# A change to a kernel

A Trainium2 kernel in raw Bass. Each change is traced through the code before it is run; then its result is given, and at the end why.

## The inputs

From the reference program:

~~~python
D_MODEL = 1024
BATCH = 1
SEQ = 256
DEPTH = 1
HEAD_DIM = 64
RWKV_HEADS = 6
RWKV_W = RWKV_HEADS * HEAD_DIM
D_DECAY_LORA = 64
D_AAA_LORA = 64
D_GATE_LORA = 128
RWKV_SPLITS = (RWKV_W, RWKV_W, RWKV_W, D_DECAY_LORA, D_AAA_LORA, D_GATE_LORA)
RWKV_COLS = sum(RWKV_SPLITS)
GN_EPS = 64e-5
NSA_Q_HEADS = 6
NSA_KV_GROUPS = 2
NSA_Q_PER_KV = NSA_Q_HEADS // NSA_KV_GROUPS
NSA_W = NSA_Q_HEADS * HEAD_DIM
NSA_KV_W = NSA_KV_GROUPS * HEAD_DIM
NSA_N_BRANCH = 3
NSA_SPLITS = (NSA_W,) + (NSA_KV_W,) * 6 + (NSA_Q_HEADS * NSA_N_BRANCH,)
NSA_COLS = sum(NSA_SPLITS)
CMP_LEN = 32
CMP_STRIDE = 16
CMP_HIDDEN = 128
SEL_LEN = 64
SEL_TOPK = 16
WINDOW = 512
Q_BLOCK = 64
FORCED_BONUS = 1e3
NEG_INF = -1e30
S5_GROUPS = 16
S5_CH = 16
S5_W = S5_GROUPS * S5_CH
S5_STATE = 64
DT_MIN = 0.001
DT_MAX = 0.1
D_MIX = RWKV_W + NSA_W + S5_W
N_IN = RWKV_COLS + NSA_COLS + S5_W
D_FF = 2816
CONV_W = 3
PLE_DIM = 256
NORM_EPS = 1e-6
DEPTH_2 = 2
N_POOL_LAYERS = DEPTH_2 // 2
ATTN_BLOCK = 128
def setup_inputs(seed=0):
    out = dict(first_inputs(seed))
    for name, value in second_inputs(seed + 1).items():
        if name != "x":
            out[name + "_2"] = value
    return out
def setup_inputs(seed=0):
    import zlib
    import numpy as np
    out = dict(_drawn_inputs(seed))
    spreads = {}
    factors = {'post_mix_norm': 3.738,
     'pre_ffn_norm': 3.498,
     'post_ffn_norm': 4.765,
     'rw_k_k': 7.73,
     'rw_k_a': 4.228,
     'rw_gn_w': 4.828,
     'rw_gn_b': 4.522,
     'cmp_pe_k': 64.0,
     'cmp_pe_v': 8.0,
     's5_lam_re': 64.0,
     's5_lam_im': 25.6,
     's5_log_dt': 26.544,
     's5_b_re': 36.896,
     's5_b_im': 35.752,
     's5_c_re': 36.808,
     's5_c_im': 36.28,
     'conv_b': 3.578,
     'ple_norm': 8.0,
     'ada_b_2': 3.27,
     'norm1_g_2': 7.089,
     'norm2_g_2': 4.892,
     'pool_scale_2': 3.654,
     'kv_norm_g_2': 8.0,
     'kv_ada_b_2': 8.0,
     'ffn_conv_b_2': 8.0}
    for name, (base, spread) in spreads.items():
        noise = np.random.default_rng([zlib.crc32(name.encode()), seed]).standard_normal(out[name].shape)
        drawn = base * np.exp(spread * noise) if base else spread * noise
        out[name] = __import__('jax').numpy.asarray(drawn.astype(out[name].dtype))
    for name, factor in factors.items():
        out[name] = (out[name] * factor).astype(out[name].dtype)
    return out
~~~

## The kernel

This version passes the check below. Parts that the changes do not touch are left out, as marked.

~~~python
import itertools
import math
from contextlib import ExitStack
import concourse.bass as bass
from concourse import mybir
F32 = mybir.dt.float32
F32R = mybir.dt.float32r
ALU = mybir.AluOpType
ACT = mybir.ActivationFunctionType
AX = mybir.AxisListType
P = 128
T = 256
D = 1024
KT = D // P
FF = 2816
FT = FF // P
HD = 64
BANKS = 8
SLOTS = 6
SLOT = 2048
# ... lines 21 to 54 left out
def two_block_kernel(nc, a, out):
    ctx = ExitStack()
    with ctx:
# ... lines 58 to 86 left out
        block3 = sb("block3", 3)
        block2 = sb("block2", 2)
        row_ok = sb("row_ok", 2)
        par = sb("par", 6 * P + 8)
        dt_rows = sb("dt_rows", 2)
        dt_wide = sb("dt_wide", P)
        drv = sb("drv", 32)
        cond = sb("cond", KT)
        first_gain = sb("first_gain", KT)
        gain_rows = sb("gain_rows", P, KT)
        mod = sb("mod", 112)
        gsc = sb("gsc", 40)
        pT = shaped(sb("pT", 2 * T), 2, T)
        h = shaped(sb("h", KT * T), KT, T)
        rs = sb("rs", 16)
        gn_small = shaped(sb("gn_small", 24), 2, 3, 2, 2)
        HN, ARENA0, ARENA = SLOTS * SLOT, SLOTS * SLOT + 2 * KT * T, 27520
        def place(name, off, dtype, *dims):
            with ExitStack() as brief:
                if off:
                    brief.enter_context(nc.sbuf_tensor(name + "_offset", [P, off], F32))
                flat = brief.enter_context(nc.sbuf_tensor(name, [P, math.prod(dims)], dtype))
            return shaped(flat, *dims)
# ... lines 110 to 117 stand in the diff
            n = math.prod(dims)
            assert off + n <= ARENA, (off, dims)
            flat = arena[:, off:off + n]
            return flat if len(dims) == 1 else shaped(flat, *dims)
        def parts(name, off, *dims):
            assert off + math.prod(dims) <= ARENA
            return place(name, ARENA0 + off, F32R, *dims)
        banks = ctx.enter_context(nc.psum_tensor("banks", [P, BANKS, 512], F32))
        xtok = at(0, 2, D)
        stage = at(2048, 6, P)
        ptok = at(2816, 2, T)
        zs = at(0, RW_TILES, T)
        kcs = at(2816, 4, T)
        kd = at(3840, 4, T)
        qT = at(4864, 3, T)
        vtok = at(5632, 2, T)
        gate = at(6144, 2, 18)
        uT = at(6208, 2, T)
        lora_w = at(6720, 384)
        g2_w = at(7104, 384)
        cw2 = at(7488, 3, HD)
        M0 = 7680
        tabC, tabS = at(M0, 8, T), at(M0 + 2048, 8, T)
# ... lines 141 to 158 left out
        otok = at(M0 + 14480, 2, 384)
        chid = at(NB, P)
        hid = at(NB + 768, 2, 32)
        kcT = at(NB + 896, 2, NCMP)
        vbd = at(NB + 928, 2, 3, HD)
        csc = at(NB + 1312, 2, 6, 32)
        cst = at(NB + 1696, 2, 4, 6)
        nst = at(NB + 1744, 4, 4, 2)
        cpt = (at(M0 + 14032, 2, P), at(NB + P, 2, P))
        hidv = at(M0 + 14288, 2, 3, 32)
        W = [at(M0 + 768 * i, 3, T) for i in range(12)]
        TM = [[at(M0 + 768 * i, 2, 3, P) for i in range(6)] + [at(M0 + 15360 + 768 * i, 2, 3, P) for i in range(3)],
              [at(o, 2, 3, P) for o in (2816, 3584, 4352, 5664, 6432, M0 + 17664, M0 + 18432)] +
              [place("hn_a", HN, F32, 2, 3, P), place("hn_b", HN + KT * T, F32, 2, 3, P)]]
        KEEP = [[at(M0 + 12288 + 768 * i, 2, 3, P) for i in range(4)],
                [TM[0][4], TM[0][5], TM[1][7], at(768, 2, 3, P)]]
        tok4 = [at(M0 + 9216, 4, 3, P), at(5664, 4, 3, P)]
        AM = [at(M0 + 10752, 3, 2, P), place("am_1", HN + KT * T, F32, 3, 2, P)]
        AU = [at(M0 + 11520, 3, 2, P), at(1536, 3, 2, P)]
        EB, HB = at(M0, 4, 3, P), at(M0 + 1536, 4, 3, P)
        ST = at(2816, 7, 3, P)
        Pend = at(5632, 3, 8)
        assert M0 + 17664 <= ARENA
# ... lines 182 to 189 stand in the diff
        assert 13312 + FT * T <= HI0
        ct = at(5632, 2, 2, T)
        eT = at(8192, KT, T)
        eb, sqb, yb = at(6656, KT, T), at(8704, KT, T), at(10752, KT, T)
        pu = at(10240, KT, T)
        pv = at(12288, 2, D)
        dk, dv, dq = at(0, 2, 6, T), at(3072, 2, 2, 3, T), at(6144, 2, 6, T)
        late_sums = at(0, 512)
        dsc = [shaped(late[:, 6 * T:9 * T], 2, 3 * P), at(9216, 2, 6 * P)]
        dpt = [(at(18808, 3, P), shaped(late[:, 9 * T:9 * T + 3 * P], 3, P)), (at(10752, 6, P), at(11520, 6, P))]
        attn = at(12288, KT, T)
        dst = at(14336, 4, 3, 2)
        hn2 = at(14400, KT, T)
        hn2_lo, hn2_hi = parts("hn2_lo", 14400, KT, T), parts("hn2_hi", 16448, KT, T)
        assert 18496 + 39 * KT <= 18808 and 18808 + 3 * P <= HI0
        late_pad = at(18496, KT, 39)
        outt = at(0, 2, D)
        dint = at(12288, 2, T)
        wide_sb = at(12800, T)
        def rows(x, pat, **k):
            return x.rearrange(pat, **k)
        vecs = [("pre_mix", rows(a["pre_mix_norm"], "l (j p) -> (l j) p", p=P)),
                ("post_mix", rows(a["post_mix_norm"], "l (j p) -> (l j) p", p=P)),
# ... lines 213 to 256 left out
        def kmaj(w, c0, c1, k0=0, k1=KT):
            return w.rearrange("(k p) n -> p k n", p=P)[:, k0:k1, c0:c1]
# ... lines 259 to 293 left out
        for f in range(3):
# ... lines 295 to 298 left out
            for m in range(4):
                for i in range(3):
                    chunk_src["down", f, m, i] = k256(ffn_down[f], m, 8 * i, min(8 * i + 8, FT))
# ... lines 302 to 320 left out
        psum_ready = sem("psum_ready")
# ... lines 322 to 334 left out
        def given_back(job):
# ... lines 336 to 347 left out
            if job[0] == "uu" and job[1] > 0:
                return sem("act_split"), FT * job[1] + job[2] + 1
# ... lines 350 to 356 left out
        def half_no(x, f, j):
            return 2 * (FT - 2) * (f - 1) + 4 * (j // 2 - 1) + 2 * x + j % 2 + 1
# ... lines 359 to 375 left out
        conv_base = [0, 2 * FT, 3 * FT]
# ... lines 377 to 387 left out
        def _(pe):
# ... lines 389 to 458 left out
                    n, m = src.shape[0], src.shape[1]
                    last = nc.tensor.transpose(b[0:m, off:off + n], src, ident[0:n, 0:n])
                    off += n
                close(last)
            def tile(job, key, c0, rhs, part=0, kts=KT, m=P, first=None, n=T):
                b = opened(job)
                w = chunk(key)[part]
                for k in range(kts):
                    if first:
                        first(k)
                    l = w[:, k, c0:c0 + m]
                    last = mm(b[0:m, 0:n], l, rhs[:, k, :], start=(k == 0), stop=(k == kts - 1))
                close(last)
            def three_passes(o, w, x, start, stop):
                (w_lo, w_hi), (x_lo, x_hi) = w, x
                mm(o, w_hi, x_hi, start=start, stop=False)
                mm(o, w_hi, x_lo, start=False, stop=False)
                return mm(o, w_lo, x_hi, start=False, stop=stop)
            def two_passes(b, w, pair, high, start, stop):
                w_lo, w_hi = w
                mm(b, w_hi, pair, start=start, stop=False, skip_group_check=True)
                return mm(b[:, T:2 * T], w_lo, high, start=False, stop=stop, skip_group_check=True)
            def paired_tile(job, key, c0):
# ... lines 482 to 488 stand in the diff
                b = opened(job)
                w = chunk(key)
                for k in range(KT):
                    last = three_passes(b[0:m, 0:T], [v[:, k, c0:c0 + m] for v in w], [v[:, k, :] for v in x],
                                        k == 0, k == KT - 1)
                close(last)
            def split_rows(job, outs, key, x):
                b = opened(job)
                w = chunk(key)
                for cols_, cut in outs:
                    for k in range(KT):
                        last = three_passes(b[:, cols_], [v[:, k, cut] for v in x], [v[:, k, :] for v in w],
                                            k == 0, k == KT - 1)
                close(last)
            def steadied(o, n):
                for _ in range(n):
                    mm(o[:, 0:T], steady[:, :], steady[:, :].unsqueeze(1).broadcast_to([P, 2, P]))
            def first_tiles(rnd, jobs, x, ks=tuple(range(KT)), ms=None, norm=None, idle=0):
                low, high = x
                todo = []
                if norm is not None:
                    b_ms = opened(("ms", norm[0]))
                for job, key, c0 in jobs:
                    b = opened(job)[:, 0:T]
                    todo.append((b, [v[:, :, c0:c0 + P] for v in chunk(key)]))
                steadied(todo[0][0], idle)
                for n, k in enumerate(ks):
                    pe.wait_ge(sem("x_high"), KT * (rnd + 1) + n + 1)
                    for b, (w_lo, w_hi) in todo:
                        mm(b, w_hi[:, k, :], high[:, k, :], start=(n == 0), stop=False)
                        mm(b, w_lo[:, k, :], high[:, k, :], start=False, stop=False)
                for t, (b, (_, w_hi)) in enumerate(todo):
                    for n, k in enumerate(ks):
                        if t == 0:
                            pe.wait_ge(sem("x_split"), KT * (rnd + 1) + n + 1)
                        if t == 0 and n == KT - 1 and norm is not None:
                            mean_square_of(norm[0], b_ms, norm[1], (0,))
                        if t == len(todo) - 1 and n == KT - 1 and ms is not None:
                            gathered(ms)
                        last = mm(b, w_hi[:, k, :], low[:, k, :], start=False, stop=(n == KT - 1))
                    close(last, 2 if ms is not None and t == len(todo) - 1 else 1)
# ... lines 530 to 556 left out
            def projection(rnd, name, key, x, ms=None, ks=tuple(range(KT)), idle=0):
                tiles = [((name, m), (key, m // 2), 128 * (m % 2)) for m in range(8)]
                first_tiles(rnd, tiles[:4], x, ks, ms[0] if ms else None, idle=idle)
                for t in tiles[4:7]:
                    split_tile(*t, x)
                if ms is None:
                    split_tile(*tiles[7], x)
                    return
                last_tile(tiles[7][0], tiles[7][1], x, ms)
# ... lines 566 to 583 left out
            def ada(n=1):
                for _ in range(n):
                    if ada_left:
# ... lines 587 to 589 left out
                        first, final = i == group[0], i == group[-1]
                        if first:
# ... lines 592 to 596 left out
                        for k in range(KT):
# ... lines 598 to 602 left out
                            last = mm(banks[q:q + 32, ADA_BANK, :], x, w[:, k % 4, :],
                                      start=(first and k < 4), stop=(final and k >= 4), tile_position=(0, q),
# ... lines 605 to 628 left out
            xz = (hn_lo, hn_hi)
            zt = [(("rw", i) if i < 11 else ("q", i - 11), ("in", i // 2), 128 * (i % 2)) for i in range(14)]
            todo = []
            for job, key, c0 in zt[:2]:
                b = opened(job)[:, 0:T]
                todo.append((b, [v[:, :, c0:c0 + P] for v in chunk(key)]))
            for k in range(KT):
                pe.wait_ge(sem("x_high"), k + 1)
                for b, (_, w_hi) in todo:
                    mm(b, w_hi[:, k, :], hn_hi[:, k, :], start=(k == 0), stop=False)
            for k in range(KT):
                pe.wait_ge(sem("x_split"), k + 1)
                for b, (_, w_hi) in todo:
                    mm(b, w_hi[:, k, :], hn_lo[:, k, :], start=False, stop=False)
# ... lines 643 to 717 left out
            def compressed_scores():
# ... lines 719 to 721 left out
                for s in range(2):
                    halves = [opened(("cs", s, x)) for x in range(2)]
                    for i in range(3):
                        for x, b in enumerate(halves):
# ... lines 726 to 832 left out
            def gram(name, s):
                lw, rw = {"N": (7, 6), "L": (6, 7), "MT": (8, 6), "Rb": (7, 9), "Rk": (8, 9)}[name]
                cut = slice(s * P, s * P + P)
                halves = [(opened((name, s, p)), slice(64 * p, 64 * p + 64)) for p in range(2)]
                for c in range(3):
                    for b, q in halves:
# ... lines 839 to 999 left out
            for c, b in enumerate(gw_banks):
                for s in range(2):
                    for p in range(2):
                        last = mm(b[p * HD:p * HD + HD, s * P:s * P + P],
                                  gn_small[:, 1, c, s, p:p + 1].broadcast_to([P, HD]), ident[:, :])
                close(last)
            def spread_kept(i):
                kept = [held_back() for _ in range(4)]
                for x in range(3):
                    numbered(("xs", i, x), kept[x])
                numbered(("wd", i), kept[3])
                pe.wait_ge(sem("rs_small"), NORM_ORDER.index(i) + 1)
                for s in range(2):
                    last = mm(banks[:, kept[3], s * P:s * P + P], rs_of(i)[:, 2 + s:3 + s].broadcast_to([P, P]), ident[:, :])
                close(last, 4)
                return kept
            projection(0, "out", "out", (hn_lo, hn_hi), (1, sqb), (3, 4, 5, 6, 7, 0, 1, 2))
            ple(2)
            kept = spread_kept(1)
            down_used = [0]
            def last_turn(s, k):
                pe.wait_ge(sem("h_gained"), k + 1)
                o = P * (k % 4)
# ... lines 1023 to 1028 stand in the diff
                first_tiles(first, tiles[:begin], (hn_lo, hn_hi), norm=None if f else (2, sqb), idle=8 if f else 0)
                if f == 0:
                    for bank in kept:
                        held.remove(bank)
                    turn_of[0] = kept[0]
                    spread(2, False)
                    ada_columns()
                for t in tiles[begin:]:
                    if f:
                        paired_tile(*t)
                    else:
                        split_tile(*t, (hn_lo, hn_hi))
                for m in range(4):
                    if f == 0 and m == 2:
                        b = opened(("ms", 4))
                        pe.wait_ge(sem("eb_sum"), 1)
                        for s in range(2):
                            last = mm(b[:, s:s + 1], hn[:, 0, s * P:s * P + P], ones_mean[:, 0:1], start=(s == 0),
                                      skip_group_check=True)
                        close(last)
                    if f == 0 and m == 3:
                        spread(4, False)
                    if m == 0:
                        gathered(ms[0])
                    outs = [opened(("down", f, 2 * m + i)) for i in range(2)]
                    if m == 3:
                        current_job = current[0]
                        b_ms = opened(("ms", ms[0]))
                        current[0] = current_job
                    for c in range(3):
                        key = ("down", f, m, c)
                        w = chunk(key)
                        n = chunk_src[key][0].shape[1]
                        for i in range(2):
                            for k in range(n):
                                t = 8 * c + k
                                if m == 0 and i == 0:
# ... lines 1066 to 1072 stand in the diff
                                                        t == 0, t == FT - 1)
                            if c == 2:
                                close(last, 2 if m == i == 0 else 1)
                        if f == 2 and (m, c) == (3, 1):
                            current_job = current[0]
                            for x in range(2):
                                for s in range(2):
                                    last_banks[s, x] = opened(("fin", s, x))
                            current[0] = current_job
                            for k in (0, 1, 2, 4, 5):
                                for s in range(2):
                                    last_turn(s, k)
                        if c < 2:
                            last.then_inc(sem("down_used"), 1)
                            down_used[0] += 1
                            chunk_used[key] = (sem("down_used"), down_used[0])
                            used_at[key] = job_no["down", f, 2 * m] - 0.5
                if f < 2:
                    mean_square_of(ms[0], b_ms, ms[1], (0, 6, 7))
                    spread(ms[0])
                else:
                    mean_square_of(ms[0], b_ms, ms[1], (0, 6))
                    for s in range(2):
                        last_turn(s, 6)
# ... lines 1097 to 1102 left out
            ffn(0, 1, (3, sqb))
            projection(2, "pg", "pleg", (hn_lo, hn_hi), (5, sqb), idle=13)
# ... lines 1105 to 1125 left out
            tiles = [(("pi", m), ("pin", m // 2), 128 * (m % 2)) for m in range(8)]
            first_tiles(3, tiles[:4], (hn_lo, hn_hi), idle=9)
            split_tile(*tiles[4], (hn_lo, hn_hi))
            pe.wait_ge(sem("bands_ready"), 1)
            grouped(0)
            split_tile(*tiles[5], (hn_lo, hn_hi))
            grouped(1)
            pooled(0)
            split_tile(*tiles[6], (hn_lo, hn_hi))
            pooled(1)
            grouped(2)
            split_tile(*tiles[7], (hn_lo, hn_hi))
# ... lines 1138 to 1142 left out
            def keys(c, br, i):
                key, off = (("kv", 4 * br), 128 * i) if c == 0 else (("kv", 4 * br + c, i), 0)
                split_tile(("dk", c, br, i), key, off, (hn_lo, hn_hi))
# ... lines 1146 to 1148 left out
            def values(c, br, s):
                b = opened(("dv", c, br, s))
                w = chunk(("kv", 12 + 4 * br + c))
                for k in range(KT):
                    last = three_passes(b[:, 0:T], [v[:, k, s * P:s * P + P] for v in (hn_lo, hn_hi)],
# ... lines 1154 to 1215 left out
            first_tiles(6, [(("dk", 0, br, i), ("kv", 4 * br), 128 * i) for br in range(2) for i in range(2)],
                        (hn_lo, hn_hi), idle=8)
# ... lines 1218 to 1228 left out
            def out_passes(m, bank, ks):
                w = chunk(("do", m // 2))
                cut = slice(128 * (m % 2), 128 * (m % 2) + 128)
                for k in ks:
                    last = three_passes(banks[:, bank, 0:T], [v[:, k, cut] for v in w], (hn_lo[:, k, :], hn_hi[:, k, :]),
# ... lines 1234 to 1237 left out
                pe.wait_ge(sem("x_high"), KT * 9 + 6)
# ... lines 1239 to 1262 left out
            pe.wait_ge(sem("x_high"), KT * 10)
# ... lines 1264 to 1268 left out
            split_tile(("dw", 6), ("do", 3), 0, (hn_lo, hn_hi))
            last_tile(("dw", 7), ("do", 3), (hn_lo, hn_hi), (8, hn2))
# ... lines 1271 to 1325 left out
        def _(pool):
# ... lines 1327 to 1448 left out
            def attention_low(ks):
                for k in ks:
                    pool.wait_ge(sem("x_high"), KT * 9 + k + 1)
                    led.emit(g.tensor_tensor(hn_lo[:, k, :], attn[:, k, :], hn_hi[:, k, :].bitcast(F32), ALU.subtract),
# ... lines 1453 to 1456 left out
            for k in range(1, KT):
                pool.wait_ge(sem("squares"), square_base[2] + k + 1)
                led.emit(g.tensor_tensor(sqb[:, 0, :], sqb[:, 0, :], sqb[:, k, :], ALU.add),
# ... lines 1460 to 1463 left out
            for n, (l, sc, gn) in enumerate(((0, 1, cols("norm1", 8)), (0, 4, cols("norm2", 8)), (2, 1, cols("kv_norm", 8)),
                                             (1, 1, cols("norm1", 8, 8)))):
                c0 = 48 * l + 8 * sc
                led.emit(g.tensor_scalar(gsc[:, 8 * n:8 * n + 8], mod[:, c0:c0 + 8], 1.0, None, ALU.add))
# ... lines 1468 to 1479 left out
        def _(dve):
# ... lines 1481 to 1520 left out
                dve.wait_ge(sem("x_high"), KT + n + 1)
# ... lines 1522 to 1557 left out
                        dve.wait_ge(sem("x_high"), KT * (rnd + 1) + k + 1)
# ... lines 1559 to 1579 left out
            scaled_parts(0, lambda k: first_gain[:, k:k + 1], -1, hn_hi, hn_lo, sem("x_scaled"),
# ... lines 1581 to 1887 left out
            for k in range(3, 8):
                low_part(k - 3, hn_lo[:, k, :], hn[:, k, :], hn_hi[:, k, :])
# ... lines 1890 to 1947 left out
                stt(gw[c], gw[c], col("gn_b", c), W[11][:, c, :], ADD, ADD)
            settle()
            for c in range(3):
                tt(gw[c], gw[c], W[10][:, c, :], MUL, sem("mix_rw"))
            for c in range(3):
                low_part(5 + c, hn_lo[:, c, :], gw[c], hn_hi[:, c, :])
            def add_normed_split(i, gain, y, rnd, high, low, next_gain=None):
                wide, x = norm_scale(i)
                scaled = []
                for k in range(KT + 2):
                    if k < KT:
                        if k >= 3:
                            dve.wait_ge(sem("x_split"), KT * (rnd + 1) + k - 2)
                        stt(x[k % 3], y[:, k, :], col(gain, k), wide, MUL, MUL)
                        scaled.append(led.count["dve_own"])
                    if 1 <= k <= KT:
                        own_done(scaled[k - 1])
                        tt(x[(k - 1) % 3], h[:, k - 1, :], x[(k - 1) % 3], ADD, sem("h_ready"))
                    if k >= 2:
                        dve.wait_ge(sem("h_copied"), KT * (rnd - 1) + k - 1)
                        if next_gain is None:
                            tt(low[:, k - 2, :], x[(k - 2) % 3], high[:, k - 2, :].bitcast(F32), SUB, sem("x_split"))
                        else:
# ... lines 1971 to 1976 stand in the diff
                    return bank_of(("ug", f, j))[:, T:2 * T] if f == 0 else bank_of(("uu", f, j))[:, 0:T]
                def joined(x, j):
                    b = take((("ug", "uu")[x], f, j))
                    dve.wait_ge(sem("half_copied"), half_no(x, f, j))
                    tt(b[:, 0:T], b[:, T:2 * T], ct[:, j % 2, 1, :], ADD, sem("half_joined"))
                def product(j):
                    u = j % 2
                    if f and j > 1:
                        joined(1, j)
                        settle()
                    dve.wait_ge(sem("gate_act"), FT * f + j + 1)
                    if f:
                        take(("uu", f, j))
                    else:
                        placed(("uu", f, j))
                    other, y = ct[:, u, 1 if f == 0 else 0, :], in_psum(j)
                    tt(act_hi[:, j, :], other, y, MUL)
                    tt(y, other, y, MUL, sem("act_ready"))
                def act_low(j):
                    dve.wait_ge(sem("act_ready"), FT * f + j + 1)
                    tt(act_lo[:, j, :], in_psum(j), act_hi[:, j, :].bitcast(F32), SUB, sem("act_split"))
                def convolved(x, j, between=None):
                    nm = ("ug", "uu")[x]
# ... lines 2000 to 2018 left out
                for j in range(0, FT, 2):
# ... lines 2020 to 2031 left out
                act_low(FT - 1)
# ... lines 2033 to 2041 left out
            def modulated(i, n, rnd, low, high, shift, **k):
                return scaled_parts(i, lambda k: gsc[:, 8 * n + k:8 * n + k + 1], rnd, high, low, sem("x_scaled"), shift, **k)
            for k in range(1, 6):
                add_square(1, k, sqb)
            add_normed_split(1, "post_mix", yb, 1, hn_hi, hn_lo, "pre_ffn")
# ... lines 2047 to 2068 left out
            for k in range(1, 6):
                add_square(3, k, sqb)
            add_normed_split(3, "post_ffn", yb, 2, hn_hi, hn_lo)
# ... lines 2072 to 2074 left out
            for m in range(KT + 1):
# ... lines 2076 to 2083 left out
                    stt(h[:, m - 1, :], g, 0.5, h[:, m - 1, :], MUL, ADD, sem("h_ready"))
                if m >= 4:
                    add_square(5, m - 3, sqb)
            dve.wait_ge(sem("gains"), 4)
            modulated(5, 0, 3, hn_lo, hn_hi, 0)
            def grouped(gq):
                b = take(("pv", gq, 1))
                copy(pv[:, 1, gq * T:gq * T + T], b[:, 0:T], *freed(("pv", gq, 1)))
            def pooled(m):
                dve.wait_ge(sem("pp_scaled"), m + 1)
                low_part(32 + m, eT_lo[:, m, :], bank_of(("pp", m))[:, T:2 * T], eT_hi[:, m, :])
            grouped(0)
            grouped(1)
            for m in range(4):
                pooled(m)
            grouped(2)
            pooled(4)
            pooled(5)
            grouped(3)
            pooled(6)
            pooled(7)
            for m in range(8):
                b = take(("po", m))
                stt(h[:, m, :], b[:, 0:T], mc(0, 2, m), h[:, m, :], MUL, ADD, *freed(("po", m)))
                if 2 <= m <= 6:
                    add_square(6, m - 1, hn)
            settle()
            modulated(6, 1, 5, hn_lo, hn_hi, 24)
            ffn(1)
            settle()
            wide, _ = modulated(7, 2, 6, hn_lo, hn_hi, 96)
            dve.wait_ge(sem("x_split"), KT * 8)
            modulated(7, 3, 7, hn2_lo, hn2_hi, 48, slots=(wide, second_slots))
            slopes48 = dilated_slopes(48)
            def dil_bias(i):
                hp, s = i // 2, i % 2
                nk = P * (s + 1)
                if i >= 2:
                    dve.wait_ge(psum_ready, job_no["dp", i - 2, 1, s] + 1)
                for job, brs in (("da", (0, 1)), ("db", (2,))) if s else (("da", (0, 1, 2)),):
                    for x in range(2):
                        b = take((job, i, x))
                        for n, br in enumerate(brs):
                            stt(dsc[s][:, x, br * nk:br * nk + nk], bdist[:, br, s, 0:nk],
                                -float(slopes48[16 * br + 2 * hp + x]), b[:, n * nk:n * nk + nk], MUL, ADD,
                                *(freed((job, i, x)) if br == brs[-1] else (None, None)))
                settle()
                led.emit(v.tensor_reduce(dst[:, i % 4, 0, :], dsc[s], AX.X, ALU.max, negate=True), sem("dil_max"))
            def dil_inverse(i):
                s = i % 2
                dve.wait_ge(sem("dil_probs"), 2 * i + 2)
                rec(dst[:, i % 4, 2, :], dst[:, i % 4, 1, :], sem("dil_rec"))
            def dil_parts(i):
                if i % 2:
# ... lines 2138 to 2145 left out
                y = attn[:, i // 2, s * P:s * P + P]
                copy(y, b[:, P:2 * P])
                settle()
                tt(y, b[:, 0:P], y, MUL, *freed(("dy", i)))
            led.emit(v.memset(late_pad, 0.0))
            settle()
            ts(late_pad[:, :, 7], cond[:, :], 0.5, MUL, signal=sem("pad_ready"))
            dil_bias(0)
            dil_inverse(0)
            for i in range(16):
                if i < 15:
                    dil_bias(i + 1)
                if i > 0:
                    dil_out(i - 1)
                dil_parts(i)
                if i < 15:
                    dil_inverse(i + 1)
            dil_out(15)
            for m in (6, 7):
                low_part(64 + m, hn_lo[:, m, :], attn[:, m, :], hn_hi[:, m, :])
            for m in range(8):
                b = take(("dw", m))
                stt(h[:, m, :], b[:, 0:T], mc(1, 2, m), h[:, m, :], MUL, ADD, *freed(("dw", m)))
                for k in {5: (1, 2, 3, 4), 6: (5,)}.get(m, ()):
                    add_square(8, k, hn2)
            settle()
            modulated(8, 4, 9, hn_lo, hn_hi, 72)
            ffn(2)
            settle()
            placed(("ms", 9))
            rec(rs_of(9)[:, 2:4], rs_of(9)[:, 0:2], sem("rs_small"))
            settle()
            for x in range(2):
                b = take(("fin", 0, x))
                ts(outt[:, 0, 512 * x:512 * x + 512], b, rs_of(9)[:, 2:3], MUL, signal=freed(("fin", 0, x))[0],
                   value=freed(("fin", 0, x))[1])
        @block.scalar
        def _(act_):
            led = Ledger(act_, sem("act_own"))
            take0 = taker(act_)
            sum_jobs = [("adas", False), ("adas", True)]
            settle = led.settle
            def af(o, x, func=ACT.Identity, signal=None, value=None, **k):
                led.emit(nc.scalar.activation(o, x, func, **k), signal, value)
            def sums_before(job):
                while sum_jobs and job_no[sum_jobs[0]] < job_no[job]:
                    aj = sum_jobs.pop(0)
                    af(late_sums if aj[1] else sums, take0(aj), ACT.Identity, *freed(aj))
            split_order = sorted(split_no, key=split_no.get)
            chunk_order = sorted(chunk_no, key=chunk_no.get)
            high_done = [0]
            def reach(job, limit=99):
                sums_before(job)
# ... lines 2199 to 2225 left out
                af(x_hi, x, ACT.Identity, sem("x_high"), **k)
# ... lines 2227 to 2415 left out
            def ple(m):
                b = take0(("pl", m))
                af(eb[:, m, :], b[:, 0:T], ACT.Identity, *freed(("pl", m)))
            for c in range(3):
                af(zs[:, 3 + c, :], take0(("gm", c))[:, 0:T], ACT.Square, sem("gn_sq"))
            for c in range(3):
                af(zs[:, c, :], bank_of(("gm", c))[:, 0:T], ACT.Identity, *freed(("gm", c)))
            sqrt_table()
            b = take0(("gv",))
            af(gn_small[:, 0].rearrange("p a b c -> p (a b c)"), b[:, 0:12], ACT.Sqrt, *freed(("gv",)), bias=gn_eps_col)
            for m in (0, 1, 4, 5, 6, 7):
                ple(m)
            reach(("gw", 2), 1)
            for c in range(3):
                act_.wait_ge(sem("mix_rw"), c + 1)
                high_part(hn_hi[:, c, :], bank_of(("gw", c))[:, 0:T])
            def out_squares(i, jobs, y, k0=0):
                sqrt_table()
                for k, job in enumerate(jobs, k0):
                    b = take(job) if k < 7 else take0(job)
                    o = sqb[:, k, :] if k else take0(("acc", i))[:, 0:T]
                    af(o, b[:, 0:T], ACT.Square, sem("squares"))
                    af(y[:, k, :], b[:, 0:T], ACT.Identity, *freed(job))
# ... lines 2439 to 2444 stand in the diff
                    if f == 0:
                        if j or x:
                            reach((("ug", "uu")[x], f, j))
                        act_.wait_ge(sem("normed"), 4 * (j // 2) + 2 * x + j % 2 + 1)
                        b = bank_of((("ug", "uu")[x], f, j))
                    else:
                        b = take(("ug", f, j))
                        if j > 1:
                            act_.wait_ge(sem("half_joined"), half_no(x, f, j))
                    if j >= 2:
                        act_.wait_ge(sem("act_ready" if x or f else "gate_act"), FT * f + j - 1)
                    w, bc = W0 + 2 * n + 22 * x + j, B0 + 22 * x + j
                    af(ct[:, j % 2, x, :], b[:, 0:T], ACT.Identity, sem("conv_own"), scale=par[:, w:w + 1],
                       bias=par[:, bc:bc + 1])
                def gated(j):
                    if f or j:
                        reach(("uu", f, j))
                    t = ct[:, j % 2, 0, :]
                    if f == 0:
                        act_.wait_ge(sem("conv_done"), j + 1)
                        af(bank_of(("ug", f, j))[:, T:2 * T], t, ACT.Gelu_apprx_tanh, sem("gate_act"))
                    else:
                        act_.wait_ge(*freed(("ug", f, j)))
# ... lines 2468 to 2473 left out
                for j in range(0, FT, 2):
# ... lines 2475 to 2497 left out
            for k in range(KT):
# ... lines 2499 to 2502 left out
                af(sqb[:, k, :], x[k % 3], ACT.Square, sem("squares"))
# ... lines 2504 to 2510 left out
            act_.wait_ge(psum_ready, job_no["uu", 0, FT - 1] + 1)
# ... lines 2512 to 2522 left out
            def gate_square(k):
                act_.wait_ge(sem("h_ready"), 2 * KT + k + 1)
                o = sqb[:, k, :] if k else take0(("acc", 5))[:, 0:T]
# ... lines 2526 to 2535 left out
            modulate(5, 1, hn_hi, 0)
# ... lines 2537 to 2539 left out
            def grouped(gq):
                b = take(("pv", gq, 0))
                af(pv[:, 0, gq * T:gq * T + T], b[:, 0:T], ACT.Identity, *freed(("pv", gq, 0)))
            def pooled(m):
                b = take(("pp", m))
                high_part(eT_hi[:, m, :], b[:, 0:T], scale=col("pool_scale", m))
                af(b[:, T:2 * T], b[:, 0:T], ACT.Identity, sem("pp_scaled"), scale=col("pool_scale", m))
            for m in range(5):
                pool_in(m)
            grouped(0)
            pool_in(5)
            grouped(1)
            for m in (0, 1):
                pooled(m)
            pool_in(6)
            for m in (2, 3):
                pooled(m)
            grouped(2)
            pool_in(7)
            for m in (4, 5):
                pooled(m)
            grouped(3)
            for m in (6, 7):
                pooled(m)
            summed_squares(6, hn, lambda k: gone(("po", k), 99 if k < 7 else 0))
            root(6)
            modulate(6, 2, hn_hi, 24)
            ffn(1)
            summed_squares(7, hn, lambda k: gone(("down", 1, k), 99 if k < 7 else 0))
            root(7)
            modulate(7, 3, hn_hi, 96)
            reach(("dk", 0, 0, 0))
            modulate(7, 4, hn2_hi, 48, second_slots)
            def keys_out(c, br, i):
                b = take(("dk", c, br, i))
                af(dk[:, c % 2, 2 * br + i, :], b[:, 0:T], ACT.Identity, *freed(("dk", c, br, i)))
            def values_out(c, br, s):
                b = take(("dv", c, br, s))
                af(dv[:, c % 2, s, br, :], b[:, 0:T], ACT.Identity, *freed(("dv", c, br, s)))
            def queries_out(c, br, i):
                b = take0(("dq", c, br, i)) if (c, i) == (3, 1) else take(("dq", c, br, i))
                af(dq[:, c % 2, 2 * br + i, :], b[:, 0:T], ACT.Identity, *freed(("dq", c, br, i)), scale=0.125)
            def projected(c):
                for br in range(3):
                    yield keys_out(c, br, 0)
                for br in range(3):
                    yield queries_out(c, br, 0)
                for br in range(3):
                    for s in range(2):
                        yield values_out(c, br, s)
                for br in range(3):
                    yield keys_out(c, br, 1)
                for br in range(3):
                    yield queries_out(c, br, 1)
# ... lines 2594 to 2612 left out
                    for s in range(2):
                        act_.wait_ge(*freed(("dy", 2 * k + s)))
                    high_part(hn_hi[:, k, :], attn[:, k, :])
            dil_exp(0)
            for _ in range(FIRST_SHARE):
                next(coming, None)
            for i in range(16):
                if i >= 2:
                    act_.wait_ge(psum_ready, job_no["dy", i - 2] + 1)
                for x in range(2):
                    b = take(("dp", i, x, 0)) if 0 < i < 12 else take0(("dp", i, x, 0))
                    af(dpt[i % 2][x][:, 0:3, :], shaped(b[:, 0:384], 3, P), ACT.Identity, *freed(("dp", i, x, 0)))
                if i < 15:
                    dil_exp(i + 1)
                for _ in range(SHARES[i]):
                    next(coming, None)
                if i == 11:
                    attention_high(range(5))
                if i == 12:
                    reach(("dp", 12, 1, 0))
                    attention_high((5,))
                if 12 <= i < 15:
                    reach(("da", i + 2, 0) if i < 14 else ("dy", 14))
            attention_high((6, 7))
            summed_squares(8, hn2, lambda k: gone(("dw", k), 99 if k < 7 else 0))
            root(8)
            modulate(8, 5, hn_hi, 72)
            ffn(2)
            sqrt_table()
            for k in range(KT):
                gone(("down", 2, k), 99 if k < 7 else 0)
                o = hn[:, k, :] if k else take0(("acc", 9))[:, 0:T]
                af(o, h[:, k, :], ACT.Square, sem("squares"))
                af(h_last[:, k, :], h[:, k, :], ACT.Identity, sem("h_gained"), scale=col("final", k))
            root(9)
            act_.wait_ge(sem("rs_small"), NORM_ORDER.index(9) + 1)
            for x in range(2):
                b = take0(("fin", 1, x))
                af(outt[:, 1, 512 * x:512 * x + 512], b, ACT.Identity, *freed(("fin", 1, x)), scale=rs_of(9)[:, 3:4])
_INS = ['x', 'p', 'pre_mix_norm', 'post_mix_norm', 'pre_ffn_norm', 'post_ffn_norm', 'w_in', 'w_out', 'shift_mu',
        'rw_w0', 'rw_w2', 'rw_a0', 'rw_a2', 'rw_g2', 'rw_k_k', 'rw_k_a', 'rw_r_k', 'rw_gn_w', 'rw_gn_b', 'cmp_pe_k',
        'cmp_pe_v', 'cmp_w1_k', 'cmp_w2_k', 'cmp_w1_v', 'cmp_w2_v', 's5_lam_re', 's5_lam_im', 's5_log_dt', 's5_b_re',
        's5_b_im', 's5_c_re', 's5_c_im', 's5_d', 's5_w_glu', 'w_up', 'conv_w', 'conv_b', 'w_down', 'w_ple', 'ple_norm',
        'w_ple_gate', 'c_2', 'ada_w_2', 'ada_b_2', 'norm1_g_2', 'norm2_g_2', 'pool_w_in_2', 'pool_w_grp_2',
        'pool_scale_2', 'pool_w_out_2', 'kv_norm_g_2', 'kv_ada_w_2', 'kv_ada_b_2', 'w_kv_2', 'attn_w_q_2',
        'attn_w_o_2', 'ffn_w_up_2', 'ffn_conv_w_2', 'ffn_conv_b_2', 'ffn_w_down_2', 'final_g_2']
def kernel(**inputs):
    import numpy as _np
    import concourse.bacc as _bacc
    from concourse import mybir as _mybir
    from concourse.bass_utils import run_bass_kernel_spmd as _run
    nc = _bacc.Bacc("TRN2", target_bir_lowering=False, num_devices=1)
    arrays, args = {}, {}
# ... lines 2666 to 2673 left out
~~~

## The check

Each version is built for the chip and then run in the instruction-level simulator with its race detector on. The run must end, and the outputs must be finite and agree with the reference within bounds. A version can fail by a data race, a semaphore race, a deadlock, NaN or inf, wrong values, a read of memory that it has not written, or a refusal by the build. The simulator fills memory that was never written with NaN and refuses most reads of bytes that still belong to an earlier tile. The race detector takes semaphore waits and drains, with what follows from them, as order. Queue order serves between TensorE's matmuls and transposes, except in the row-tile case below; on another engine it does not order a compute instruction's write after an earlier compute instruction's read, whatever the distance. It also counts as data races, when nothing orders them, two engines on one PSUM bank and 32-partition quadrant, reads included; two matmuls from different row tiles of one tiling mode into one bank and quadrant; and two Pool instructions in which different Q7 cores both read or both write the same 16 partitions, the cores being counted from each operand's start partition. A wait on an engine's compute instruction covers its earlier compute instructions. Most reads of SBUF or PSUM bytes last written under another tensor's name are refused, padding included.

## Change 1, to the kernel above

~~~diff
--- before.py
+++ after.py
@@ -110,8 +110,8 @@
         ring = place("ring", 0, F32, SLOTS, SLOT)
         ring_lo = place("ring_lo", 0, F32R, SLOTS, SLOT)
         hn = place("hn", HN, F32, KT, T)
-        hn_pair = place("hn_pair", HN, F32R, 2, KT, T)
-        hn_lo, hn_hi = hn_pair[:, 0], hn_pair[:, 1]
+        hn_pair = place("hn_pair", HN, F32R, KT, 2, T)
+        hn_lo, hn_hi = hn_pair[:, :, 0, :], hn_pair[:, :, 1, :]
         h_last = place("h_last", HN + KT * T, F32, KT, T)
         arena = place("arena", ARENA0, F32, 1, ARENA)[:, 0, :]
         def at(off, *dims):
@@ -182,8 +182,9 @@
         HI0 = ARENA - HI_SLOTS * SLOT
         ring_hi = parts("ring_hi", HI0, HI_SLOTS, SLOT)
         act = at(0, FT, T)
-        act_pair = parts("act_pair", 0, 2, 13312)[:, :, 0:FT * T].rearrange("p a (t n) -> p a t n", n=T)
-        act_lo, act_hi = act_pair[:, 0], act_pair[:, 1]
+        act_pair = parts("act_pair", 6656, FT, 2, T)
+        act_parts = [(parts("act_lo", 0, FT, T), parts("act_hi", 13312, FT, T))] + \
+            [(act_pair[:, :, 0, :], act_pair[:, :, 1, :])] * 2
         early_pair = parts("early_hi", M0 + 6144, 2, SLOT)
         early_hi = [early_pair[:, 0, :], early_pair[:, 1, :], parts("early_third", M0 + 17664, 1, SLOT)[:, 0, :]]
         eT_lo, eT_hi = parts("eT_lo", 8192, KT, T), parts("eT_hi", 0, KT, T)
@@ -482,7 +483,7 @@
                 b = opened(job)
                 w = chunk(key)
                 for k in range(KT):
-                    last = two_passes(b, [v[:, k, c0:c0 + P] for v in w], hn_pair[:, :, k, :], hn_hi[:, k, :],
+                    last = two_passes(b, [v[:, k, c0:c0 + P] for v in w], hn_pair[:, k, :, :], hn_hi[:, k, :],
                                       k == 0, k == KT - 1)
                 close(last)
             def split_tile(job, key, c0, x, m=P):
@@ -1023,6 +1024,7 @@
                 return nc.tensor.transpose(last_banks[s, k // 4][:, o:o + P], h_last[:, k, s * P:s * P + P], ident[:, :])
             last_banks = {}
             def ffn(f, first, ms):
+                act_lo, act_hi = act_parts[f]
                 tiles = [((nm, f, 2 * i + x), (nm, f, i), 128 * x) for i in range(FT // 2) for nm in ("ug", "uu")
                          for x in range(2)]
                 begin = 4 if f else 3
@@ -1066,7 +1068,7 @@
                                     pe.wait_ge(sem("act_split"), FT * f + t + 1)
                                 halves = [v[:, k, i * P:i * P + P] for v in w]
                                 if f and 2 * m + i < 7:
-                                    last = two_passes(outs[i], halves, act_pair[:, :, t, :], act_hi[:, t, :],
+                                    last = two_passes(outs[i], halves, act_pair[:, t, :, :], act_hi[:, t, :],
                                                       t == 0, t == FT - 1)
                                 else:
                                     last = three_passes(outs[i][:, 0:T], halves, (act_lo[:, t, :], act_hi[:, t, :]),
@@ -1971,6 +1973,7 @@
                             stt(low[:, k - 2, :], x[(k - 2) % 3], col(next_gain, k - 2), high[:, k - 2, :].bitcast(F32),
                                 MUL, SUB, sem("x_split"))
             def ffn(f):
+                act_lo, act_hi = act_parts[f]
                 W0, B0, n = (row0["conv_w"], row0["conv_b"], 44) if f == 0 else \
                     (row0["fconv_w"] + 66 * (f - 1), row0["fconv_b"] + 22 * (f - 1), 22)
                 def in_psum(j):
@@ -2439,6 +2442,7 @@
             def modulate(i, n, high, sh, slots=None):
                 high_parts(i, n, high, lambda k: mod[:, sh + k:sh + k + 1], slots)
             def ffn(f):
+                act_lo, act_hi = act_parts[f]
                 W0, B0, n = (row0["conv_w"], row0["conv_b"], 44) if f == 0 else \
                     (row0["fconv_w"] + 66 * (f - 1), row0["fconv_b"] + 22 * (f - 1), 22)
                 def own(x, j):
~~~

### Trace

Step 1. The hunks in order.
- `hn_pair` goes from `2, KT, T` to `KT, 2, T` at HN. `hn_lo` and `hn_hi` become the interleaved halves. `hn`, `h_last`, `hn_a`, `hn_b` and `am_1` keep their offsets.
- `act_pair` moves to arena offset 6656 as `FT, 2, T`. A new list `act_parts` holds separate `act_lo` (0) and `act_hi` (13312) for f = 0, and the pair for f = 1 and 2.
- `paired_tile` takes `hn_pair[:, k, :, :]` as its moving operand.
- The PE, DVE and ACT `ffn` bodies each bind `act_lo, act_hi = act_parts[f]`.
- The down projection takes `act_pair[:, t, :, :]`.
- No semaphore, PSUM bank or job number changes.

Step 2. Matmul operand shapes. The old `hn_pair[:, :, k, :]` was [P, 2, 256] with a step of 2048 elements between the halves. The new `hn_pair[:, k, :, :]` is [P, 2, 256] with a step of 256, so it is contiguous. Both stream 512 columns with low first and high second. `two_passes` then adds `w_lo` times high into `b[:, T:2 * T]`, which is the high half in both layouts. 512 fp32 columns fill exactly one 2 KiB bank, the limit the Trainium skill's PSUM page gives for one matmul. At k = 0, 3 and 7, `hn_hi[:, k, :]` addresses the second half of the same pair. The operands are legal and the arithmetic is unchanged.

Step 3. Space for `act_pair`. It holds 22 * 2 * 256 = 11264 elements, from 6656 to 17920. The assert `13312 + FT * T <= HI0` gives HI0 of at least 18944, so the pair ends below the high ring. `ct` is `at(5632, 2, 2, T)`, from 5632 to 6656, and touches the pair without overlapping it. For f = 0, `act_lo` covers 0 to 5632 and `act_hi` 13312 to 18944. These are the bytes that the old slices gave.

Step 4. Does the new place of the pair hit something live at f = 1 or 2? `eb`, `sqb` and `yb` cover 6656 to 12800. Squares 1, 3 and 5 use `sqb`, and all of them are before `ffn(1)`. In `ffn(1)` and `ffn(2)` the squares that follow go to `hn`. `pu`, `pv` and `eT` feed the `po` jobs, whose results reach `h` before `modulated(6, ...)`. `attn`, `dsc`, `dpt` and `hn2` lie inside 6656 to 17920. `hn2_lo` and `hn2_hi` are written only by the modulations of norm 7, after `ffn(1)`, whose squares need the down jobs. Before `ffn(2)`, the square sum in `hn2` is read for norm 8 and the modulation follows its root. Nothing printed collides.

Step 5. Names in the act hunk. `act_hi[:, j, :]` is written by `tt(act_hi[:, j, :], other, y, MUL)` and `act_lo` by `act_low`, both through the binding for the same f. PE uses `act_pair` only under `if f and ...`, and for f = 1 or 2 the binding is made of views of `act_pair`. For f = 0 it uses the separate names through `three_passes`. Writer and reader share a name each time.

Step 6. Byte map at HN, in elements relative to HN.
- `hn[k]` sits at 256k, unchanged.
- Old layout: `hn_lo[k]` at 256k, `hn_hi[k]` at 2048 + 256k.
- New layout: `hn_lo[k]` at 512k, `hn_hi[k]` at 512k + 256.
- The new `hn_lo[3]` is 1536 to 1792, which is `hn[6]`. The new `hn_hi[3]` is 1792 to 2048, which is `hn[7]`.
- `h_last` at 2048 to 4096 covers the low and high parts of k = 4 to 7.

The old layout made `hn_lo[k]` the same bytes as `hn[k]`, and nothing in `hn_hi` touched `hn`. That relation is lost except at k = 0.

Step 7. Who depends on that relation? The squares for norms 6, 7 and 9 go to `hn`. The mean squares read `hn[0]`, `hn[6]` and `hn[7]`, and the next modulation needs their result, so it writes the pair later. For the final norm, `h_last` starts at 2048 and `hn` ends at 2048, so those two still do not overlap. For norm 4, PE reads `hn[:, 0, ...]` after the wait on `eb_sum`. That slot is still `hn_lo[0]`, and the up tiles precede it on PE. The lines that form it are left out. These uses survive as far as printed.

Step 8. The place where parts 3 to 7 of the input of `projection(0, "out", ...)` are split:
`for k in range(3, 8): low_part(k - 3, hn_lo[:, k, :], hn[:, k, :], hn_hi[:, k, :])`.
The helper's body is left out, but its operands match the other low parts: output, value, high part. The difference of the last two goes into the first. Run by hand on DVE with the new layout:
- k = 3 reads `hn[3]` at 768 and `hn_hi[3]` at 1792, and writes `hn_lo[3]` at 1536 to 1792.
- k = 4 reads `hn[4]` at 1024 and writes 2048 to 2304.
- k = 5 reads `hn[5]` at 1280 and writes 2560 to 2816.
- k = 6 reads `hn[6]` at 1536 to 1792. Those bytes were written at k = 3 as `hn_pair`.
- k = 7 reads `hn[7]` at 1792 to 2048, which must already hold `hn_hi[3]`, since the k = 3 trip read it.

Could `hn[6]` be written again between k = 3 and k = 6? The loop holds only the low parts. Another engine writing `hn[6]` then would destroy `hn_lo[3]`, which `projection(0, "out", ...)` reads in its order starting with 3. So no arrangement that keeps k = 3 ahead of k = 6 serves both. In the old layout each trip was in place and harmed only its own slot.

Step 9. The ACT side. The instructions that fill `hn_hi[3]` to `hn_hi[7]` are left out. They have to take their values from `hn[3]` to `hn[7]`. If they go in ascending k, writing `hn_hi[3]` destroys `hn[7]` before `hn_hi[7]` is made, and that read too meets bytes last written under `hn_pair`. In addition, the DVE write of `hn_lo[3]` and the ACT read of `hn[6]` now share bytes. A wait on the third high part alone would not order them, so a race is possible. Whether the unseen wait is wider cannot be told.

Step 10. A second overlap. `hn_b` and `am_1` occupy 2048 to 2816. The old high parts 3 to 7 began at 2816 and stayed clear. The new `hn_lo[4]`, `hn_hi[4]` and `hn_lo[5]` cover exactly those bytes. If ACT makes the high parts while the recurrence still uses `hn_b`, that is another clobber or race. The order lies in left-out lines.

Step 11. Weighing. The act hunks and the new PE operands hold. The interleaving of `hn_pair` breaks the aliasing with `hn`. The fault independent of schedule is the read of `hn[6]` and `hn[7]` after those bytes became `hn_lo[3]` and `hn_hi[3]`, and the check refuses most reads of bytes last written under another tensor's name. A data race between ACT and DVE on the same bytes is the main rival for first place, and wrong values would follow if neither were caught. The forecast is a refused read of another tensor's data.

Verdict before the run: it reads memory that it has not written, or goes out of bounds (chance of passing: 4 in 100).

### Result

The version failed with a data race.

~~~text
RaceCondition: Single-core race (core 0)
READ(hn) without proper synchronization with prior op WRITE(hn_pair) which is Activation instruction #145, but this READ is only synchronized with Activation instructions through #144.
Prior Instruction I-15254 : ACT Activation wait:S[psum_ready]>=122 out=[dt.float32r@hn_pair_set+1792:[[4096, 128], [1, 256]]] in=[dt.float32@banks_set+2048:[[4096, 128], [1, 256]], 0, 1, 0] func=ActivationFunctionType.Identity  update:S[x_high]++1
Current Instruction I-15265 : ACT Activation wait:S[bank_free3]>=12 out=[dt.float32r@hn_pair_set+3840:[[4096, 128], [1, 256]]] in=[dt.float32@hn_set+1792:[[2048, 128], [1, 256]], 0, 1, 0] func=ActivationFunctionType.Identity  update:S[x_high]++1
~~~

## Trying a fix

Step 9 found this overlap. ACT writes `hn_hi[3]` at `hn_pair` +1792 (#145), then reads `hn[7]` at `hn` +1792 for `hn_hi[7]` at +3840, synchronized only through #144. Ordering them would keep the overwrite, so the earlier rounds need separate halves; only `ffn(1)` and `ffn(2)` need the interleaved pair.

~~~diff
--- before.py
+++ after.py
@@ -111,6 +111,8 @@
         ring_lo = place("ring_lo", 0, F32R, SLOTS, SLOT)
         hn = place("hn", HN, F32, KT, T)
+        hn_parts = place("hn_parts", HN, F32R, 2, KT, T)
+        hn_lo, hn_hi = hn_parts[:, 0], hn_parts[:, 1]
         hn_pair = place("hn_pair", HN, F32R, KT, 2, T)
-        hn_lo, hn_hi = hn_pair[:, :, 0, :], hn_pair[:, :, 1, :]
+        pair_lo, pair_hi = hn_pair[:, :, 0, :], hn_pair[:, :, 1, :]
         h_last = place("h_last", HN + KT * T, F32, KT, T)
         arena = place("arena", ARENA0, F32, 1, ARENA)[:, 0, :]
@@ -484,5 +486,5 @@
                 w = chunk(key)
                 for k in range(KT):
-                    last = two_passes(b, [v[:, k, c0:c0 + P] for v in w], hn_pair[:, k, :, :], hn_hi[:, k, :],
+                    last = two_passes(b, [v[:, k, c0:c0 + P] for v in w], hn_pair[:, k, :, :], pair_hi[:, k, :],
                                       k == 0, k == KT - 1)
                 close(last)
@@ -1029,5 +1031,6 @@
                          for x in range(2)]
                 begin = 4 if f else 3
-                first_tiles(first, tiles[:begin], (hn_lo, hn_hi), norm=None if f else (2, sqb), idle=8 if f else 0)
+                first_tiles(first, tiles[:begin], (pair_lo, pair_hi) if f else (hn_lo, hn_hi),
+                            norm=None if f else (2, sqb), idle=8 if f else 0)
                 if f == 0:
                     for bank in kept:
@@ -2112,5 +2115,5 @@
                     add_square(6, m - 1, hn)
             settle()
-            modulated(6, 1, 5, hn_lo, hn_hi, 24)
+            modulated(6, 1, 5, pair_lo, pair_hi, 24)
             ffn(1)
             settle()
@@ -2173,5 +2176,5 @@
                     add_square(8, k, hn2)
             settle()
-            modulated(8, 4, 9, hn_lo, hn_hi, 72)
+            modulated(8, 4, 9, pair_lo, pair_hi, 72)
             ffn(2)
             settle()
@@ -2568,5 +2571,5 @@
             summed_squares(6, hn, lambda k: gone(("po", k), 99 if k < 7 else 0))
             root(6)
-            modulate(6, 2, hn_hi, 24)
+            modulate(6, 2, pair_hi, 24)
             ffn(1)
             summed_squares(7, hn, lambda k: gone(("down", 1, k), 99 if k < 7 else 0))
@@ -2641,5 +2644,5 @@
             summed_squares(8, hn2, lambda k: gone(("dw", k), 99 if k < 7 else 0))
             root(8)
-            modulate(8, 5, hn_hi, 72)
+            modulate(8, 5, pair_hi, 72)
             ffn(2)
             sqrt_table()
~~~

With separate halves, `hn_hi[3]` starts at 2816 and misses `hn[7]`; each `hn_lo[k]` again matches `hn[k]`. Norms 6 and 8 write the pair only after the mean square, and PE reads it under the same name. The span stays 4096 elements and no count changes. The remaining risks are a left-out user of the pair in rounds 5 or 9, and the moved `act_pair`, whose new bytes from 6656 no run has yet reached. Chance of passing: 77 in 100.

The patched version passed the check.

The pass confirms that separate halves remove the overlap and that `ffn(1)` and `ffn(2)` run on the interleaved pair; the patched version was not run on a chip. The patch cures the fault, and gives up interleaving in the other rounds, which have no `two_passes` on `hn_pair`. The try's "the earlier rounds" is too narrow: norm 7, between the two, uses separate halves too. The `act_pair` hunks passed only together with the patch.

## Why change 1 failed

The deciding rule comes from the check and the message: order inside ACT comes from waits and drains, and queue order alone does not make this read safe. Before the change no wait was needed here, because `hn_hi[3]` began at 2816, outside `hn`.

A chip would be harmed too (not run): both values are needed, and with the high part of k = 3 written before `hn[7]` is read, the shared bytes cannot serve both.

The trace in hindsight. Step 11 put the refused read of another tensor's data first and named ACT against DVE as the race. Step 9 already had the right bytes, but asked about order only between ACT and DVE and never whether the two ACT instructions were ordered with each other. The Trainium skill's VectorE page gives a like case: a ScalarE accumulator output used as the next op's `scale` without a semaphore is read stale. A new dependency inside ACT had no reason to be covered by the old waits.

Step 9 was also false in saying that the high parts 3 to 7 all come from `hn`: the message shows `hn_hi[3]` made from `banks`. Step 4 was false in placing all of `dsc` and `dpt` inside 6656 to 17920: `dsc[0]` and one half of `dpt[0]` are views of `late`, and the other half of `dpt[0]` starts at 18808; this has no part in the fault.

Step 8's clash, `hn_lo[3]` on `hn[6]`, is real arithmetic, but no run reached a report of it. The patched version lacks it, and also lacks step 10's overlap of parts 4 and 5 with `hn_b`, since the separate halves put these low and high parts back.

To carry over. When a buffer that aliases another by offset is re-laid, recompute which slots now share bytes at every use of the old names. Where both values are still needed, the bytes must be kept apart. Where one may replace the other, look for a wait or a drain, or what follows from them, even where writer and reader are both on ACT.
